# A change to a kernel

A Trainium2 kernel in raw Bass. Each change is traced through the code before it is run; then its result is given, and at the end why.

## The inputs

From the reference program:

~~~python
D_MODEL = 1024
BATCH = 1
SEQ = 1024
DEPTH = 1
GRID_W = 64
CTX_LEN = 256
MLA_HEADS = 8
QK_NOPE = 64
QK_ROPE = 32
V_HEAD = 64
Q_LORA = 384
KV_LORA = 256
Q_BLOCK = 128
ROPE_THETA = 10000.0
MLA_SCALE = (QK_NOPE + QK_ROPE) ** -0.5
M_HEADS = 4
M_DQK = 64
M_DV = 128
CHUNK = 128
N_EXPERTS = 32
TOP_K = 4
D_FF = 1024
SWIGLU_LIMIT = 7.0
SWIGLU_ALPHA = 1.702
MOE_BLOCK = 128
EPS = 1e-6
MLA_WIDTH = MLA_HEADS * V_HEAD
MLSTM_WIDTH = M_HEADS * M_DV
MIX_WIDTH = MLA_WIDTH + MLSTM_WIDTH
IN_SPLITS = (Q_LORA, KV_LORA, QK_ROPE, M_HEADS * M_DQK, M_HEADS * M_DQK, MLSTM_WIDTH, MLSTM_WIDTH, 4 * M_HEADS)
IN_WIDTH = sum(IN_SPLITS)
kernel_name = "hybrid_mla_mlstm_moe_dit_block"
_drawn_inputs = setup_inputs
def setup_inputs(seed: int = 0) -> dict:
    key = jax.random.key(seed)
    ks = jax.random.split(key, 24)
    L, D = DEPTH, D_MODEL
    nrm = lambda k, shape, scale: jax.random.normal(k, shape, jnp.float32) * scale
    gain = lambda k, shape: 1.0 + nrm(k, shape, 0.05)
    b_gates = (nrm(ks[9], (L, 4, M_HEADS), 0.3) + jnp.array([0.0, 3.0, 0.0, 3.0], jnp.float32)[None, :, None]).reshape(L, 4 * M_HEADS)
    return {
        "x": nrm(ks[0], (BATCH, SEQ, D), 1.0),
        "c": nrm(ks[1], (BATCH, D), 1.0),
        "ctx": nrm(ks[2], (BATCH, CTX_LEN, D), 1.0),
        "c_ctx": nrm(ks[3], (D,), 1.0),
        "w_mod": nrm(ks[4], (L, D, 6 * D), D ** -0.5),
        "b_mod": nrm(ks[5], (L, 6 * D), 0.01),
        "norm1_g": gain(ks[6], (L, D)),
        "w_in": nrm(ks[7], (L, D, IN_WIDTH), D ** -0.5),
        "b_gates": b_gates,
        "q_norm_g": gain(ks[8], (L, Q_LORA)),
        "w_uq": nrm(ks[10], (L, Q_LORA, MLA_HEADS * (QK_NOPE + QK_ROPE)), Q_LORA ** -0.5),
        "kv_norm_g": gain(ks[11], (L, KV_LORA)),
        "w_ukv": nrm(ks[12], (L, KV_LORA, MLA_HEADS * (QK_NOPE + V_HEAD)), KV_LORA ** -0.5),
        "m_norm_g": gain(ks[13], (L, MLSTM_WIDTH)),
        "w_out": nrm(ks[14], (L, MIX_WIDTH, D), MIX_WIDTH ** -0.5),
        "norm2_g": gain(ks[15], (L, D)),
        "router_w": nrm(ks[16], (L, D, N_EXPERTS), D ** -0.5),
        "router_b": nrm(ks[17], (L, N_EXPERTS), 0.01),
        "w_gu": nrm(ks[18], (L, N_EXPERTS, D, 2 * D_FF), D ** -0.5),
        "b_gu": nrm(ks[19], (L, N_EXPERTS, 2 * D_FF), 0.01),
        "w_down": nrm(ks[20], (L, N_EXPERTS, D_FF, D), D_FF ** -0.5),
        "b_down": nrm(ks[21], (L, N_EXPERTS, D), 0.01),
        "final_norm_g": gain(ks[22], (D,)),
    }
def setup_inputs(seed=0):
    import zlib
    import numpy as np
    out = dict(_drawn_inputs(seed))
    spreads = {}
    factors = {'q_norm_g': 6.347, 'router_b': 3.201, 'b_gu': 8.0, 'b_down': 8.0}
    for name, (base, spread) in spreads.items():
        noise = np.random.default_rng([zlib.crc32(name.encode()), seed]).standard_normal(out[name].shape)
        drawn = base * np.exp(spread * noise) if base else spread * noise
        out[name] = __import__('jax').numpy.asarray(drawn.astype(out[name].dtype))
    for name, factor in factors.items():
        out[name] = (out[name] * factor).astype(out[name].dtype)
    return out
~~~

## The kernel

This version passes the check below. Parts that the changes do not touch are left out, as marked.

~~~python
from contextlib import contextmanager
import numpy as np
import concourse.bass as bass
from concourse import mybir
F32 = mybir.dt.float32
F32R = mybir.dt.float32r
BF16 = mybir.dt.bfloat16
I32 = mybir.dt.int32
U32 = mybir.dt.uint32
ALU = mybir.AluOpType
ACT = mybir.ActivationFunctionType
AX = mybir.AxisListType
P = 128
# ... lines 14 to 17 left out
TX = SEQ // P
# ... lines 19 to 23 left out
MH, MQK, MV = 4, 64, 128
NE, TOPK, FF = 32, 4, 1024
# ... lines 26 to 39 left out
def semaphores(nc, phase):
    taken = []
    def sem(name):
        taken.append(nc.alloc_semaphore(f"{phase}_{name}"))
        return taken[-1]
# ... lines 45 to 47 left out
    def __init__(self, eng, sem, start=0):
        self.eng, self.sem, self.start, self.n = eng, sem, start, 0
    def done(self, ins):
        ins.then_inc(self.sem, 1)
        self.n += 1
        self.eng.wait_ge(self.sem, self.start + self.n)
class Memory:
# ... lines 55 to 58 left out
    def run(self, offset, items):
        out = []
        for name, shape, dt in items:
            out.append(self.at(name, shape, dt, offset))
            size = int(np.prod(shape[1:])) * (2 if dt == BF16 else 4)
            offset += -(-size // 32) * 32
        return out, offset
def phase_modulation(nc, a, m, PS):
    WIDE = 2 * D
    with semaphores(nc, "modulation") as sem:
        s_rows, s_id = sem("c_rows_in"), sem("ident_ready")
        s_cd, s_ct, s_exp = sem("mod_chain_dve"), sem("c_cols_ready"), sem("exp_ready")
        s_col, s_silu = sem("c_cols_kept"), sem("silu_ready")
        s_w = [sem(f"wmod_in{k}") for k in range(KD)]
        s_mm, s_kept, s_t = sem("mod_rows_done"), sem("mod_rows_kept"), sem("mod_rows_transposed")
        s_v, s_vt, s_ld = sem("vec_rows_in"), sem("vec_rows_transposed"), sem("loads_done")
        wch = [m.at(f"wmod{k}", [P, WIDE], F32, SB0 + 4608 + 8192 * k) for k in range(KD)]
        (crow, ccol, cexp, vrows, mrows), _ = m.run(m.R1, [
# ... lines 77 to 83 left out
        (m.x0, m.x1), _ = m.run(m.R1 + 32768 + 4 * KEYS + 8192, [("x0", [P, D], F32), ("x1", [P, D], F32)])
        with nc.Block() as block:
            @block.sync
            def _(sp):
                sp.dma_start(crow[0:KD, :], a["c"].rearrange("a (k p) -> (a k) p", p=P)).then_inc(s_rows, 16)
                sp.dma_start(crow[KD:2 * KD, :], a["c_ctx"].rearrange("(k p) -> k p", p=P)).then_inc(s_rows, 16)
# ... lines 90 to 98 left out
            def _(pool):
# ... lines 100 to 105 left out
            def _(dve):
                chain = Chain(dve, s_cd)
# ... lines 108 to 119 left out
                dve.wait_ge(s_mm, 1)
# ... lines 121 to 130 left out
            def _(pe):
                pe.wait_ge(s_id, 2)
                pe.wait_ge(s_rows, 32)
# ... lines 134 to 142 left out
                mm.then_inc(s_mm, 1)
# ... lines 144 to 148 left out
            def _(act):
# ... lines 150 to 160 left out
def phase_projection(nc, a, m, PS):
# ... lines 162 to 164 left out
    with semaphores(nc, "projection") as sem:
        s_ca, s_cd = sem("proj_chain_act"), sem("proj_chain_dve")
# ... lines 167 to 182 left out
        s_rows, s_kw, s_u, s_c = sem("gate_rows_stored"), sem("context_k_weighted"), sem("context_products_done"), sem("context_state_updated")
        m.s_bc = [sem(f"gate_rows_spread{b}") for b in range(4)]
        o_lat = SB0 + 4608 + 4 * (TX * MH * MV + NT * MH * (MV + 1) + NT * MH * MQK + 2 * SEQ)
        (wm,), end = m.run(o_lat, [("later_wmod", [P, KD, 512], F32)])
        assert end <= m.W
        (xn, bm), end = m.run(SB0 + 4608, [("xn", [P, D], F32), ("later_bmod", [P, TX, P], F32)])
        assert end <= SB0 + 4608 + 4 * TX * MH * MV
        hx = [m.at(f"hx{t}", [P, KD, P], F32, m.R1 + 4096 * t if t < 8 else m.R1 + 32768 + 4 * KEYS + 4096 * (t - 8)) for t in range(NT)]
        after_hx = m.R1 + 32768 + 4 * KEYS + 8192
        (junk, st, mraw, mrow0, mrow1), end = m.run(after_hx + 8192, [
# ... lines 193 to 196 left out
        (cqn, ckvn, krn, krt, selp, kw0, kw1), end = m.run(after_hx, [
# ... lines 198 to 200 left out
        (gg, gab, gln, ra, rwi, rem, rm, rws, mprev, rdec, m.qcol, m.dcol), end = m.run(m.wA_at, [
# ... lines 202 to 207 left out
        (m.mkT,), end = m.run(m.R1, [("mkT", [P, 2, SEQ], F32)])
        assert end <= m.R1 + 2 * 4096
        m.rowm, m.roww = [], []
        for b in range(4):
            (x, y), end = m.run(end, [(f"rowm{b}", [P, MH, P], F32), (f"roww{b}", [P, 2, P], F32)])
# ... lines 213 to 215 left out
        (cst0, cst1), end = m.run(m.R1 + 5 * 4096, [("cst0", [P, 2, MV + 1], F32), ("cst1", [P, 2, MV + 1], F32)])
# ... lines 217 to 236 left out
        with nc.Block() as block:
            @block.gpsimd
            def _(pool):
# ... lines 240 to 265 left out
            def _(sp):
# ... lines 267 to 291 left out
                for d in range(2):
                    dst = a["rowm"][:, d, :].rearrange("t (h n) -> h t n", n=P)
                    sp.dma_start(dst, rm[32 * d:32 * d + MH, :].rearrange("h (t n) -> h t n", n=P)).then_inc(s_rows, 16)
                    for e in range(2):
                        dst = a["roww"][:, d, e, :].rearrange("t (c n) -> c t n", n=P)
                        sp.dma_start(dst, rwi[32 * d + e:32 * d + MH:2, :].rearrange("c (t n) -> c t n", n=P)).then_inc(s_rows, 16)
                sp.wait_ge(s_rows, 6 * 16)
# ... lines 299 to 301 left out
            def _(act):
# ... lines 303 to 368 left out
            def _(dve):
# ... lines 370 to 532 left out
            def _(pe):
# ... lines 534 to 650 left out
def phase_mlstm(nc, a, m, PS):
# ... lines 652 to 654 left out
    with semaphores(nc, "mlstm") as sem:
        s_cd = sem("mlstm_chain_dve")
# ... lines 657 to 659 left out
        (m.hsum,), end = m.run(m.W, [("hsum", [P, TX, MH * MV], F32)])
        (ptt0, ptt1, ewt0, ewt1, qw0, qw1, other, small), end = m.run(end, [
# ... lines 662 to 665 left out
        m.early, m.early_end = m.run(m.early_at, [
# ... lines 667 to 686 left out
        with nc.Block() as block:
            @block.sync
            def _(sp):
# ... lines 690 to 698 left out
            def _(pool):
# ... lines 700 to 713 left out
            def _(act):
# ... lines 715 to 726 left out
            def _(dve):
                c = Chain(dve, s_cd)
# ... lines 729 to 759 left out
            def _(pe):
# ... lines 761 to 796 left out
def phase_attention(nc, a, m, PS):
# ... lines 798 to 805 left out
    with semaphores(nc, "attention") as sem:
# ... lines 807 to 813 left out
        s_s, s_mx, s_nt, s_nh, s_nl = sem("scores_done"), sem("max_ready"), sem("max_transposed"), sem("max_hi"), sem("max_lo")
# ... lines 815 to 818 left out
        (m.w_out,), m.after_w_out = m.run(SB0 + 4608 + 4 * TX * MH * MV, [("w_out", [P, KD, D], F32)])
        base = m.W + 4 * TX * MH * MV
        items, end = m.run(base, [
            ("attnT", [P, HEADS // 2, SEQ], F32), ("qTh0", [DQ + 1, SEQ], F32R), ("qTh1", [DQ + 1, SEQ], F32R),
            ("qTl0", [DQ + 1, SEQ], F32R), ("qTl1", [DQ + 1, SEQ], F32R), ("kTl1", [DQ + 1, KEYS], F32R)])
        m.attnT, qTh0, qTh1, qTl0, qTl1, kTl1 = items
        assert end <= m.early_at
        items, end = m.run(m.early_end, [
# ... lines 827 to 829 left out
        negmax, acc0, pair_i, qraw, rtmp, msv, msln = items
# ... lines 831 to 833 left out
        (kTh0, kTh1, kTl0), end = m.run(m.R1, [
            ("kTh0", [DQ + 1, KEYS], F32R), ("kTh1", [DQ + 1, KEYS], F32R), ("kTl0", [DQ + 1, KEYS], F32R)])
        (probT, acc1, vall), at_end = m.run(end, [("probT", [P, NT, HALF], F32), ("acc1", [P, HALF], F32), ("vall", [P, NT, HEADS, VH], F32)])
# ... lines 837 to 840 left out
        (v0, v1, ones), _ = m.run(m.after_w_out, [("v0", [P, NT, VH], F32), ("v1", [P, NT, VH], F32), ("ones", [P, VH], F32)])
        qTh, qTl, kTh, kTl, v, wqh, wkh = (qTh0, qTh1), (qTl0, qTl1), (kTh0, kTh1), (kTl0, kTl1), (v0, v1), (wq0, wq1), (wk0, wk1)
        m.w_lo = m.at("w_lo", [P, KD, D], F32R, SB0 + 4608 + 4 * TX * MH * MV)
        m.w_hi = [m.at(f"w_hi{k}", [P, D], F32R, SB0 + 4608 + 4096 * k if k < 4 else 205472 + 4096 * (k - 4)) for k in range(KD)]
        m.W_EARLY = 3
        o_cq = SB0 + 4608 + 4 * (TX * MH * MV + NT * MH * (MV + 1) + NT * MH * MQK + 2 * SEQ)
        m.out_early, m.out_early_end = m.run(o_cq, [
# ... lines 848 to 865 left out
        with nc.Block() as block:
            @block.sync
            def _(sp):
# ... lines 869 to 892 left out
            def _(pool):
# ... lines 894 to 914 left out
                pool.memset(ones[:, :], 1.0).then_inc(s_cs, 1)
                heads(pool, body)
            @block.scalar
            def _(act):
# ... lines 919 to 989 left out
            def _(dve):
# ... lines 991 to 1013 left out
                def maxima(h, lo, hi):
                    for u in range(lo, hi):
                        dve.wait_ge(s_s, h * NQ + (u + 1))
                        dve.tensor_reduce(negmax[:, u:u + 1], flat[:, 0:KEYS], AX.X, ALU.max, negate=True).then_inc(s_mx, 1)
# ... lines 1018 to 1094 left out
            def _(pe):
                def project_q(h, j):
                    pe.wait_ge(s_rot, h + 1)
                    if not (isinstance(h, int) and h == 0):
                        pe.wait_ge(s_mx, h * NQ)
# ... lines 1100 to 1119 left out
                def scores(h, j, u):
# ... lines 1121 to 1125 left out
                    else:
                        pe.wait_ge(s_mx, h * NQ + u)
# ... lines 1128 to 1130 left out
                def max_rows(h, half):
                    pe.wait_ge(s_mx, h * NQ + NQ // 2 * (half + 1))
# ... lines 1133 to 1162 left out
                def output_rows(h, half):
# ... lines 1164 to 1166 left out
                    mm = pe.matmul(PS[VH:P, O0, :], ones[:, :], acc[half][:, :], start=True, stop=True)
# ... lines 1168 to 1173 left out
                project_v(3)
                for u in range(NQ):
                    scores(0, 0, u)
                    if u < NT - 4:
                        project_v(u + 4)
                    if u == 5:
                        max_rows(0, 0)
                pe.wait_ge(s_v, NT)
                pe.wait_ge(s_cs, 3)
                def body(h, j, more):
                    if more:
                        project_q(h + 1, 1 - j)
                    max_rows(h, 1)
                    if not (isinstance(h, int) and h == 0):
                        output_rows(h - 1, 1)
                    for n in range(4):
                        key_scores(h, j, n)
                    if more:
                        project_k(h + 1, 1 - j)
                    for n in range(4, NT):
                        key_scores(h, j, n)
                    todo = [(0, i) for i in range(NT // 2)] + [(None, n) for n in range(NT, NST)] + [(1, i) for i in range(NT // 2)]
                    slot = {0: 0, 2: 1, 5: 2, 8: 3, 10: 4, 13: 5, 16: 6, 18: 7}
                    for n, (half, which) in enumerate(todo):
                        if n == 8:
                            output_rows(h, 0)
                        if more and n in slot:
                            scores(h + 1, 1 - j, slot[n])
                        if more and n == 12:
                            max_rows(h + 1, 0)
                        if half is None:
                            key_scores(h, j, which)
                        else:
                            weigh(h, j, half, which)
                heads(pe, body)
                output_rows(HEADS - 1, 1)
def phase_output(nc, a, m, PS):
    with semaphores(nc, "output") as sem:
        s_pad, s_bi, s_bp = sem("padding_rows_stored"), sem("expert_biases_in"), sem("expert_bias_parts")
        s_x = [sem("x_in0"), sem("x_in1")]
        s_cd, s_sel = sem("out_chain_dve"), sem("group_selector_ready")
        s_wh, s_wl = sem("w_out_hi_ready"), sem("w_out_lo_ready")
        s_tc, s_ch, s_cl = sem("mlstmT_in_psum"), sem("catT_hi_ready"), sem("catT_lo_ready")
        s_mm, s_x2 = sem("mixed_projected"), sem("residual_ready")
        s_ssq, s_xv, s_xr = sem("x2_square_sum"), sem("x2_variance"), sem("x2_rstd_raw")
        s_h2, s_th, s_tha, s_thd = sem("h2_ready"), sem("h2T_in_psum"), sem("h2T_lo_kept"), sem("h2T_hi_kept")
# ... lines 1220 to 1225 stand in the diff
        assert end <= m.W
        h2T = m.at("h2T", [P, KD, P], F32, m.W + 8 * TX * MH * MV + 4096)
        items, end = m.run(m.W + 8 * TX * MH * MV + 12288, [
            ("h20", [P, D], F32), ("h21", [P, D], F32), ("x20", [P, D], F32), ("x21", [P, D], F32), ("junk2", [P, D], F32),
            ("catTh0", [P, KD, P], F32R), ("catTh1", [P, KD, P], F32R), ("catTl0", [P, KD, P], F32R), ("catTl1", [P, KD, P], F32R),
            ("xst", [P, 8], F32)])
        h20, h21, x20, x21, junk, ch0, ch1, cl0, cl1, xst = items
        xt, x2, h2, catTh, catTl = (x0, x1), (x20, x21), (h20, h21), (ch0, ch1), (cl0, cl1)
        BC, KEPT = 768, 198176
        (bias_f, bhi), end = m.run(end, [("bias_f", [96, 2 * FF + D], F32), ("bhi", [96, BC], BF16)])
# ... lines 1236 to 1241 stand in the diff
        with nc.Block() as block:
            @block.sync
            def _(sp):
                for g in range(3):
                    sp.dma_start(bias_f[32 * g:32 * g + 32, 0:2 * FF], a["b_gu"].rearrange("l e n -> (l e) n")).then_inc(s_bi, 16)
                    sp.dma_start(bias_f[32 * g:32 * g + 32, 2 * FF:], a["b_down"].rearrange("l e n -> (l e) n")).then_inc(s_bi, 16)
                sp.wait_ge(s_z, 1)
                sp.dma_start(acc[TX], junk[:, :]).then_inc(s_pad, 16)
# ... lines 1250 to 1264 stand in the diff
                pool.memset(junk[:, :], 0.0).then_inc(s_z, 1)
                pool.wait_ge(s_z, 1)
                for g in range(4):
                    pool.tensor_copy(selg[32 * g:32 * g + NE, :], m.ident[32 * g:32 * g + NE, 32 * g:32 * g + NE]).then_inc(s_sel, 1)
                    pool.wait_ge(s_sel, g + 1)
                pool.wait_ge(s_bi, 96)
                for lo in range(0, 2 * FF + D, BC):
                    cols = slice(lo, lo + BC)
                    c.done(pool.tensor_copy(bhi[:, :], bias_f[:, cols]))
                    c.done(pool.tensor_copy(m.bias3[0:32, cols], bhi[0:32, :]))
                    c.done(pool.tensor_tensor(bias_f[:, cols], bias_f[:, cols], bhi[:, :], ALU.subtract))
                    c.done(pool.tensor_copy(bhi[:, :], bias_f[:, cols]))
                    c.done(pool.tensor_copy(m.bias3[32:64, cols], bhi[32:64, :]))
                    c.done(pool.tensor_tensor(bias_f[:, cols], bias_f[:, cols], bhi[:, :], ALU.subtract))
                    c.done(pool.tensor_copy(m.bias3[64:96, cols], bias_f[64:96, cols]))
            @block.scalar
            def _(act):
                act.preload_act_table_set("natural_log_exp_and_others")
                def cat_hi(t, j):
                    act.activation(catTh[j][:, 0:4, :], m.attnT[:, :, t * P:(t + 1) * P], ACT.Copy)
                    act.wait_ge(s_tc, t + 1)
                    for k in range(4):
                        ins = act.activation(catTh[j][:, 4 + k, :], PS[:, 7, k * P:(k + 1) * P], ACT.Copy, scale=m.cols[:, R_MN + k:R_MN + k + 1])
                    ins.then_inc(s_ch, 1)
                def h2t(t):
                    act.wait_ge(s_th, t + 1)
                    act.activation(h2T[:, 0:4, :], PS[:, 4, :].rearrange("p (k n) -> p k n", k=4), ACT.Copy).then_inc(s_tha, 1)
                def square(t, j):
                    act.wait_ge(s_x2, t + 1)
                    act.activation(junk[:, :], x2[j][:, :], ACT.Square, accum_out=xst[:, 0:1]).then_inc(s_ssq, 1)
                    act.wait_ge(s_xv, t + 1)
                    act.activation(xst[:, 3:4], xst[:, 1:2], ACT.Ln).then_inc(s_ln, 1)
                    act.wait_ge(s_ln, t + 1)
                    act.activation(xst[:, 2:3], xst[:, 3:4], ACT.Exp, scale=-0.5).then_inc(s_xr, 1)
                cat_hi(0, 0)
                for k in range(m.W_EARLY, KD):
                    act.activation(whi[k][:, :], m.w_out[:, k, :], ACT.Copy).then_inc(s_wh, 1)
                act.wait_ge(s_pad, 32)
                for t in range(TX + 1):
                    j = t % 2
                    if t >= 1:
                        square(t - 1, 1 - j)
                    if t + 1 < TX:
                        if t >= 1:
                            act.wait_ge(s_mm, t)
                        cat_hi(t + 1, 1 - j)
                    if t >= 1:
                        h2t(t - 1)
            @block.vector
            def _(dve):
                c = Chain(dve, s_cd)
                def newton(v, r, tmp):
                    c.done(dve.tensor_tensor(tmp, r, r, ALU.mult))
                    c.done(dve.tensor_tensor(tmp, tmp, v, ALU.mult))
                    c.done(dve.tensor_scalar(tmp, tmp, -0.5, 1.5, ALU.mult, ALU.add))
                    c.done(dve.tensor_tensor(r, r, tmp, ALU.mult))
                def cat_lo(t, j):
                    dve.wait_ge(s_ch, t + 1)
                    dve.tensor_tensor(catTl[j][:, 0:4, :], m.attnT[:, :, t * P:(t + 1) * P], catTh[j][:, 0:4, :].bitcast(F32), ALU.subtract)
                    for k in range(4):
                        ins = dve.scalar_tensor_tensor(out=catTl[j][:, 4 + k, :], in0=PS[:, 7, k * P:(k + 1) * P], scalar=m.cols[:, R_MN + k:R_MN + k + 1],
                                                       in1=catTh[j][:, 4 + k, :].bitcast(F32), op0=ALU.mult, op1=ALU.subtract)
                    ins.then_inc(s_cl, 1)
                def h2t(t):
                    dve.wait_ge(s_th, t + 1)
                    dve.tensor_copy(h2T[:, 4:8, :], PS[:, 5, :].rearrange("p (k n) -> p k n", k=4)).then_inc(s_thd, 1)
                def parts(t):
                    dve.wait_ge(s_lp, t + 1)
                    dve.tensor_copy(part[:, :], PS[:, 6, 0:P]).then_inc(s_lpk, 1)
# ... lines 1334 to 1339 stand in the diff
                        dve.wait_ge(s_x[j], 8 * (t - j))
                        dve.wait_ge(s_sx[j], 8 * (t - j))
                        dve.wait_ge(s_sh[j], 8 * (t - j))
                    ps = PS[:, 2 * j:2 * j + 2, :].rearrange("p b n -> p (b n)")
                    c.done(dve.tensor_tensor(x2[j][:, :], ps, g1bc[:, :], ALU.mult))
                    dve.tensor_tensor(x2[j][:, :], x2[j][:, :], xt[j][:, :], ALU.add).then_inc(s_x2, 1)
                def second_norm(t, j):
                    dve.wait_ge(s_ssq, t + 1)
                    dve.tensor_scalar(xst[:, 1:2], xst[:, 0:1], 1.0 / D, EPS, ALU.mult, ALU.add).then_inc(s_xv, 1)
                    dve.wait_ge(s_xr, t + 1)
                    newton(xst[:, 1:2], xst[:, 2:3], xst[:, 4:5])
                    c.done(dve.scalar_tensor_tensor(out=h2[j][:, :], in0=x2[j][:, :], scalar=xst[:, 2:3], in1=s2bc[:, :], op0=ALU.mult, op1=ALU.mult))
                    dve.tensor_tensor(h2[j][:, :], h2[j][:, :], sh2bc[:, :], ALU.add).then_inc(s_h2, 1)
                cat_lo(0, 0)
                for k in range(m.W_EARLY, KD):
                    dve.wait_ge(s_wh, k - m.W_EARLY + 1)
                    dve.tensor_tensor(wlo[:, k, :], m.w_out[:, k, :], whi[k][:, :].bitcast(F32), ALU.subtract).then_inc(s_wl, 1)
                c.done(dve.scalar_tensor_tensor(out=s2bc[:, :], in0=s2bc[:, :], scalar=1.0, in1=n2bc[:, :], op0=ALU.add, op1=ALU.mult))
                for t in range(TX + 1):
                    j = t % 2
                    if t >= 1:
                        residual(t - 1, 1 - j)
                    if t >= 2:
                        parts(t - 2)
                    if t >= 1:
                        second_norm(t - 1, 1 - j)
                    if t >= 2:
                        logits(t - 2)
                    if t + 1 < TX:
                        cat_lo(t + 1, 1 - j)
                    if t >= 1:
                        h2t(t - 1)
                parts(TX - 1)
                logits(TX - 1)
            @block.tensor
            def _(pe):
                def mlstm_transposes(t):
                    if t > 0:
                        pe.wait_ge(s_ch, t)
                        pe.wait_ge(s_cl, t)
                    for k in range(4):
                        tr = pe.transpose(PS[:, 7, k * P:(k + 1) * P], m.hsum[:, t, k * P:(k + 1) * P], m.ident[:, :])
                    tr.then_inc(s_tc, 1)
                def project(t, j, k):
                    if t == 0 and k >= m.W_EARLY:
                        pe.wait_ge(s_wl, k - m.W_EARLY + 1)
                    for n in range(2):
# ... lines 1387 to 1399 left out
                def logit_parts(t):
# ... lines 1401 to 1404 left out
                    else:
                        pe.wait_ge(s_lgd, t)
                    for k in range(KD):
                        g = k % 4
                        mm = pe.matmul(PS[32 * g:32 * g + NE, 6, 0:P], rw[:, k, :], h2T[:, k, :], start=(k < 4), stop=(k >= 4))
                    mm.then_inc(s_lp, 1)
                def logits(t):
                    pe.wait_ge(s_lpk, t + 1)
                    pe.matmul(PS[:, 6, P:P + NE], part[:, :], selg[:, :], start=True, stop=True).then_inc(s_lg, 1)
                mlstm_transposes(0)
                for t in range(TX):
                    j = t % 2
                    pe.wait_ge(s_ch, t + 1)
                    pe.wait_ge(s_cl, t + 1)
                    if t >= 2:
                        pe.wait_ge(s_x2, t - 1)
                    for k in range(KD):
                        if t >= 2 and k == 1:
                            logit_parts(t - 2)
                        if t >= 2 and k == 4:
                            logits(t - 2)
                        if t + 1 < TX and k == 5:
                            mlstm_transposes(t + 1)
                        mm = project(t, j, k)
                    mm.then_inc(s_mm, 1)
                    if t >= 1:
                        h2_transposes(t - 1, 1 - j)
                logit_parts(TX - 2)
                logits(TX - 2)
                h2_transposes(TX - 1, 1)
                logit_parts(TX - 1)
                logits(TX - 1)
NW = 12
NBLK = 64
GRID_W = 256
def expert_weights(a, m):
    w, end = m.run(SB0 + 4608, [(f"w{c}", [P, 2048], F32) for c in range(NW)])
    wv = [t.rearrange("p (k g n) -> p k g n", k=2, g=2) for t in w]
    gu_src = a["w_gu"].rearrange("l e (k p) (g j n) -> (l e) j p k g n", p=P, g=2, j=2)
    dn_src = a["w_down"].rearrange("l e (k p) n -> (l e) p k n", p=P)
    def load(sp, e, c, signal):
        if c < 8:
            for g in range(2):
                src = gu_src[e, c // 4][:, 2 * (c % 4):2 * (c % 4) + 2, g, :]
                sp.dma_start(wv[c][:, :, g, :], src).then_inc(signal, 16)
        else:
            src = dn_src[e][:, 2 * (c - 8):2 * (c - 8) + 2, :]
            sp.dma_start(w[c].rearrange("p (k n) -> p k n", k=2), src).then_inc(signal, 16)
    return w, end, load
# ... lines 1454 to 1470 stand in the diff
            ("codei", [P, TK], I32), ("coli", [P, TK], I32), ("lanei", [P, TK], I32),
            ("colf", [P, TK], F32), ("lanef", [P, TK], F32),
# ... lines 1473 to 1479 stand in the diff
            ("tokens", [P, NBLK], I32), ("gates", [P, NBLK], F32), ("table", [P, NBLK + NE + 1], I32), ("esel", [96, NBLK], BF16)])
        m.xg = m.at("xg", [P, D], F32, m.free + 4 * P * FF // P)
        CH = 2
        iota = grid[:, 0:P]
        tok1, pmod, pad1, lane = grid[:, P:P + TX], grid[:, 136:137], grid[:, 137:138], grid[:, 138:139]
# ... lines 1485 to 1497 stand in the diff
            @block.scalar
            def _(act):
                act.wait_ge(s_top, 1)
                act.activation(gt[:, :, :], gt[:, :, :], ACT.Exp).then_inc(s_exp, 1)
                for t in range(TX):
                    js = slice(TOPK * t, TOPK * t + TOPK)
                    act.wait_ge(s_cs, t // CH + 1)
                    act.activation(pairs[:, js, 0, :], colsel[:, js, :], ACT.Copy, scale=tok1[:, t:t + 1]).then_inc(s_tp, 1)
                act.preload_act_table_set("silu_and_others")
            @block.tensor
            def _(pe):
                pe.wait_ge(s_mask, 1)
                pe.matmul(PS[:, 0, 0:TX * NE], upper[:, :], mask[:, :, :], start=True, stop=True)
                pe.matmul(PS[:, 1, 0:TX * NE], ones[:, :], mask[:, :, :], start=True, stop=True).then_inc(s_cum, 1)
                for c in range(TX // CH):
                    pe.wait_ge(s_pair, c + 1)
                    pe.wait_ge(s_tp, CH * c + CH)
                    if c == TX // CH - 1:
                        pe.matmul(PS[:, 3, 0:NBLK], ones[0:NE, :], cmp_t[:, :], start=True, stop=True).then_inc(s_blk, 1)
                    for j in range(TOPK * CH * c, TOPK * CH * (c + 1)):
                        mm = pe.matmul(PS[:, 2, 0:2 * NBLK], rowsel[:, j, :], pairs[:, j, :, :], start=(j == 0), stop=(j == TK - 1))
                mm.then_inc(s_tab, 1)
            @block.vector
            def _(dve):
# ... lines 1522 to 1541 stand in the diff
                chain.done(dve.tensor_tensor(gt[:, :, :], gt[:, :, :], bc(gsum[:, :].unsqueeze(2), [P, TX, TOPK]), ALU.mult))
                dve.wait_ge(s_cum, 1)
                dve.memset(zeros[:, :], 0.0)
                chain.done(dve.memset(tot[:, 0, :], 0.0))
                for t in range(TX):
                    chain.done(dve.tensor_tensor(tot[:, t + 1, :], tot[:, t, :], PS[:, 1, t * NE:(t + 1) * NE], ALU.add))
                chain.done(dve.tensor_scalar(nbi[:, :], tot[:, TX, :], float(P - 1), None, ALU.add))
                chain.done(dve.tensor_scalar(nbi[:, :], nbi[:, :], 7, None, ALU.arith_shift_right))
                chain.done(dve.tensor_copy(nb[:, :], nbi[:, :]))
                chain.done(dve.tensor_scalar(nb[:, :], nb[:, :], 1.0, None, ALU.max))
                chain.done(dve.tensor_tensor_scan(b1[:, :], nb[:, :], zeros[:, :], 0.0, ALU.add, ALU.add))
                dve.tensor_tensor(rank[:, :, :], PS[:, 0, 0:TX * NE].rearrange("p (t e) -> p t e", e=NE), tot[:, 0:TX, :], ALU.add)
                chain.done(dve.tensor_tensor(b0[:, :], b1[:, :], nb[:, :], ALU.subtract))
                chain.done(dve.scalar_tensor_tensor(out=rank[:, :, :], in0=bc(b0[:, :].unsqueeze(1), [P, TX, NE]), scalar=float(P),
                                                    in1=rank[:, :, :], op0=ALU.mult, op1=ALU.add))
                chain.done(dve.tensor_tensor(ohc.rearrange("p (t k) e -> p t k e", k=TOPK), oh.rearrange("p (t k) e -> p t k e", k=TOPK),
                                             bc(rank[:, :, :].unsqueeze(2), [P, TX, TOPK, NE]), ALU.mult))
                chain.done(dve.tensor_reduce(code[:, :], ohc[:, :, :], AX.X, ALU.add))
                chain.done(dve.tensor_copy(codei[:, :], code[:, :]))
                dve.tensor_scalar(coli[:, :], codei[:, :], 7, None, ALU.arith_shift_right)
                chain.done(dve.tensor_scalar(lanei[:, :], codei[:, :], P - 1, None, ALU.bitwise_and))
                dve.tensor_copy(colf[:, :], coli[:, :])
                chain.done(dve.tensor_copy(lanef[:, :], lanei[:, :]))
                for c in range(TX // CH):
                    n, js = TOPK * CH, slice(TOPK * CH * c, TOPK * CH * (c + 1))
                    if c == TX // CH - 1:
                        chain.done(dve.tensor_tensor(b1d[:, :], b1[0:NE, :], m.ident[0:NE, 0:NE], ALU.mult))
                        chain.done(dve.tensor_reduce(b1c[:, :], b1d[:, :], AX.X, ALU.add))
                        dve.tensor_scalar(cmp_t[:, :], grid[0:NE, 0:NBLK], b1c[:, 0:1], None, ALU.is_ge)
                    dve.tensor_tensor(colsel[:, js, :], bc(grid[:, 0:NBLK].unsqueeze(1), [P, n, NBLK]),
                                      bc(colf[:, js].unsqueeze(2), [P, n, NBLK]), ALU.is_equal).then_inc(s_cs, 1)
                    dve.tensor_tensor(rowsel[:, js, :], bc(iota.unsqueeze(1), [P, n, P]), bc(lanef[:, js].unsqueeze(2), [P, n, P]), ALU.is_equal)
                    dve.wait_ge(s_cs, c + 1)
                    dve.tensor_tensor(pairs[:, js, 1, :], colsel[:, js, :],
                                      bc(gt.rearrange("p t k -> p (t k)")[:, js].unsqueeze(2), [P, n, NBLK]), ALU.mult).then_inc(s_pair, 1)
                chain.done(dve.tensor_scalar(used[:, :], b0[:, :], float(NW), float(-NW), ALU.mult, ALU.add))
                chain.done(dve.tensor_scalar(used[:, :], used[:, :], 0.0, None, ALU.max))
                dve.tensor_copy(m.table[:, NBLK:NBLK + NE], used[:, :])
                dve.tensor_copy(m.table[:, NBLK + NE:NBLK + NE + 1], b1[:, NE - 1:NE])
                dve.wait_ge(s_blk, 1)
                chain.done(dve.tensor_scalar(blk[:, :], PS[:, 3, 0:NBLK], float(NE - 1), None, ALU.min))
                dve.tensor_copy(m.table[:, 0:NBLK], blk[:, :])
                dve.tensor_scalar(m.esel[:, :], blk[0:96, :], pmod[0:96, :], None, ALU.is_equal)
                dve.wait_ge(s_tab, 1)
                chain.done(dve.tensor_scalar(empty[:, :], PS[:, 2, 0:NBLK], 0.0, None, ALU.is_equal))
                chain.done(dve.scalar_tensor_tensor(out=tokf[:, :], in0=empty[:, :], scalar=pad1, in1=PS[:, 2, 0:NBLK],
                                                    op0=ALU.mult, op1=ALU.add))
                dve.tensor_scalar(m.tokens[:, :], tokf[:, :], -1.0, None, ALU.add).then_inc(s_tok, 1)
                chain.done(dve.tensor_copy(m.gates[:, :], PS[:, 2, NBLK:2 * NBLK]))
def phase_experts(nc, a, m, PS):
    H = FF // 2
    SLOTS = 4
    ALPHA = 1.702
    G0, DN, TR = 0, 4, 6
    nc.clear_and_free_semaphores(RELEASED)
    nc.all_engine_barrier()
    RELEASED.clear()
    with semaphores(nc, "experts") as sem:
        s_w = [sem(f"weights_in{c}") for c in range(NW)]
        s_hi, s_lo, s_used, s_gb = sem("chunk_hi_ready"), sem("chunk_lo_ready"), sem("chunks_used"), sem("g2_rows_in")
        s_xg, s_sc = sem("rows_gathered"), sem("rows_added")
        s_step, s_yf, s_pc, s_cd = sem("indirect_dma_may_start"), sem("y_free"), sem("index_copied"), sem("expert_chain_dve")
        s_sel, s_g, s_sg = sem("selector_ready"), sem("gate_clamped"), sem("silu_ready")
        s_h, s_tp, s_eh, s_el = sem("hidden_ready"), sem("transposed"), sem("transpose_hi_kept"), sem("transpose_lo_kept")
        s_bias, s_y = sem("selector_used"), sem("y_ready")
        w = m.expert_w
        items, end = m.run(SB0 + 4608 + NW * 8192, [(f"wh{c}", [P, 2048], F32R) for c in range(SLOTS)] + [(f"wl{c}", [P, 2048], F32R) for c in range(SLOTS)]
                           + [("xTh", [P, KD, P], F32R), ("xTl", [P, KD, P], F32R), ("hTh", [P, FF // P, P], F32R),
                              ("idxg", [P, 1], I32), ("idxs", [P, 1], I32), ("gcol", [P, 1], F32), ("sel", [96, P], BF16)])
        wh, wl = items[:SLOTS], items[SLOTS:2 * SLOTS]
        xTh, xTl, hTh, idxg, idxs, gcol, sel = items[2 * SLOTS:]
        assert end <= 198176
        (hTl,), end = m.run(m.free, [("hTl", [P, FF // P, P], F32R)])
        xg = m.xg
        (hid, gc, sgm, g2bc), end = m.run(end + 4 * D, [
# ... lines 1617 to 1619 left out
        (rows, outs, fgain, sqj, ss, var, rs, rt, lg), end = m.run(SB0 + 4608, [
            ("rows", [P, TX, D], F32), ("outs", [P, TX, D], F32), ("fgain", [P, D], F32), ("sqj", [P, D], F32),
            ("ss", [P, TX], F32), ("var", [P, TX], F32), ("rs", [P, TX], F32), ("rt", [P, TX], F32), ("lg", [P, TX], F32)])
        assert end <= SB0 + 4608 + NW * 8192
# ... lines 1624 to 1628 left out
        y = m.at("y", [P, D], F32, SB0 + 512)
# ... lines 1630 to 1638 left out
        with nc.Block() as block:
            @block.sync
            def _(sp):
                sp.dma_start(g2bc[:, :], a["mod"][0:1, M_G2:M_G2 + D].to_broadcast([P, D])).then_inc(s_gb, 16)
                for c in range(NW):
                    sp.sem_inc(s_w[c], 32 if c < 8 else 16)
                with sp.Fori(1, NE) as e:
                    used = sp.value_load(m.table[0:1, bass.ds(e + T_B, 1)], min_val=0, max_val=NW * (NBLK - 2))
                    for c in range(NW):
                        sp.wait_ge(s_lo, used + (c + 1))
                        m.load_weights(sp, e, c, s_w[c])
# ... lines 1650 to 1663 left out
            def _(pool):
# ... lines 1665 to 1696 left out
            def _(pe):
# ... lines 1698 to 1712 left out
                with pe.Fori(0, n) as i:
# ... lines 1714 to 1716 left out
                    def step(c, kk):
                        if kk == 0:
                            pe.wait_ge(s_lo, i * NW + (c + 1))
                        if c < 8:
                            mm = product(G0 + 2 * (c // 4), xT, 2 * (c % 4) + kk, c % SLOTS, kk, c % 4 == 3 and kk == 1)
                        else:
                            mm = product(DN, hT, 2 * (c - 8) + kk, c % SLOTS, kk, c == NW - 1 and kk == 1)
# ... lines 1724 to 1771 left out
            def _(act):
# ... lines 1773 to 1787 left out
                with act.Fori(0, n) as i:
                    e = expert(act, i)
                    e1 = expert(act, i + 1)
                    def this(*cs):
                        for c in cs:
                            split(c, e, i * NW + (c + 1 - SLOTS))
                    def following(c):
                        split(c, e1, i * NW + (c + 1 + NW - SLOTS))
# ... lines 1796 to 1834 left out
            def _(dve):
# ... lines 1836 to 1841 left out
                def split(c, done):
                    dve.wait_ge(s_hi, done)
                    dve.tensor_tensor(wl[c % SLOTS][:, :], w[c % NW][:, :], wh[c % SLOTS][:, :].bitcast(F32), ALU.subtract).then_inc(s_lo, 1)
# ... lines 1845 to 1852 left out
                with dve.Fori(0, n) as i:
                    chain = Chain(dve, s_cd, 3 * i)
                    def this(*cs):
                        for c in cs:
                            split(c, i * NW + (c + 1))
                    def hidden(j):
                        dve.wait_ge(s_used, i * NW + (4 * j + 4))
# ... lines 1860 to 1883 left out
                    dve.wait_ge(s_used, i * NW + NW)
# ... lines 1885 to 1889 left out
                dve.wait_ge(s_lo, n * NW + SLOTS)
# ... lines 1891 to 1897 left out
SB0 = 16512
def build_program(nc, a, last=9):
# ... lines 1900 to 1906 left out
    (m.ident, m.cols, m.s1x, m.s1c, m.csilu, m.eps, m.bgates, m.cs_tab, m.sn_tab), end = m.run(SB0, [
# ... lines 1908 to 1911 left out
    assert end <= SB0 + 4608
    (m.og, m.vaug, m.mk, m.mqT, m.cqT, m.ckvT, m.g16), end = m.run(SB0 + 4608, [
# ... lines 1914 to 1917 left out
    (m.wB,), m.wA_at = m.run(end, [("w_latents", [P, KD, C_MQ + MH * MV], F32)])
    (m.wA,), m.R1 = m.run(m.wA_at, [("w_mixer", [P, KD, C_O - C_MQ + 16], F32)])
# ... lines 1920 to 1926 left out
def rope_tables():
# ... lines 1928 to 1933 left out
    cs = np.concatenate([np.ones((CTX, ROPE), np.float32), np.concatenate([cos, cos], 1)])
# ... lines 1935 to 1938 left out
def index_constants():
    grid = np.zeros((P, GRID_W), np.float32)
    lane = np.arange(P, dtype=np.float32)
    grid[:, 0:P] = lane[None, :]
    grid[:, P:P + TX] = 1 + lane[:, None] + P * np.arange(TX, dtype=np.float32)[None, :]
    grid[:, P + TX], grid[:, P + TX + 1], grid[:, P + TX + 2] = lane % NE, SEQ + 1 + lane, lane
    return grid
# ... lines 1946 to 1948 left out
def kernel(**inputs):
# ... lines 1950 to 1957 left out
    given["grid"] = index_constants()
    for name, v in given.items():
# ... lines 1960 to 1965 left out
~~~

## The check

Each version is built for the chip and then run in the instruction-level simulator with its race detector on. The run must end, and the outputs must be finite and agree with the reference within bounds. A version can fail by a data race, a semaphore race, a deadlock, NaN or inf, wrong values, a read of memory that it has not written, or a refusal by the build. The simulator fills memory that was never written with NaN and refuses most reads of bytes that still belong to an earlier tile.

## Change 1, to the kernel above

~~~diff
--- before.py
+++ after.py
@@ -1220,6 +1220,9 @@
         s_lp, s_lpk, s_lg, s_lgd = sem("logit_parts_in_psum"), sem("logit_parts_kept"), sem("logits_in_psum"), sem("logits_kept")
         s_sx, s_sh = [sem("x2_stored0"), sem("x2_stored1")], [sem("h2_stored0"), sem("h2_stored1")]
         s_z, s_ln = sem("zero_rows_set"), sem("x2_log_ready")
+        s_mx = sem("top_values_ready")
+        m.s_grid, m.s_w0 = nc.alloc_semaphore("index_constants_in"), nc.alloc_semaphore("first_expert_in")
+        m.s_rows = s_sx + s_sh
         g1bc, s2bc, sh2bc, n2bc, rw, rbbc, x0, x1 = m.out_early
         whi, wlo = m.w_hi, m.w_lo
         (selg, part), end = m.run(m.out_early_end, [("selg", [P, NE], F32), ("part", [P, P], F32)])
@@ -1236,6 +1239,9 @@
         assert end <= KEPT, end
         (m.bias3, m.logits), end = m.run(KEPT, [("bias3", [96, 2 * FF + D], BF16), ("logits", [P, TX, NE], F32)])
         assert end <= 205472, end
+        m.expert_w, after_w, m.load_weights = expert_weights(a, m)
+        (m.grid,), m.after_grid = m.run(after_w, [("grid", [P, GRID_W], F32)])
+        (m.mx, m.ix), _ = m.run(SB0 + 512 + 224 + 64, [("mx", [P, TX, 8], F32), ("ix", [P, TX, 8], U32)])
         xsrc = a["x"].rearrange("b (t p) d -> (b t) p d", p=P)
         acc = a["acc"].rearrange("(t p) d -> t p d", p=P)
         h2d = a["h2"].rearrange("(t p) d -> t p d", p=P)
@@ -1250,15 +1256,21 @@
                 sp.dma_start(h2d[TX], junk[:, :]).then_inc(s_pad, 16)
                 for t in range(TX):
                     j = t % 2
+                    if t == TX - 1:
+                        sp.wait_ge(s_mm, TX)
+                        sp.dma_start(m.grid[:, :], a["grid"][:, 0:GRID_W]).then_inc(m.s_grid, 16)
+                        m.load_weights(sp, 0, 0, m.s_w0)
                     sp.wait_ge(s_x2, t + 1)
                     if t + 2 < TX:
                         sp.dma_start(xt[j][:, :], xsrc[t + 2]).then_inc(s_x[j], 16)
                     sp.dma_start(acc[t], x2[j][:, :]).then_inc(s_sx[j], 16)
+                    if t == TX - 1:
+                        for c in range(1, 3):
+                            m.load_weights(sp, 0, c, m.s_w0)
                     sp.wait_ge(s_h2, t + 1)
                     sp.dma_start(h2d[t], h2[j][:, :]).then_inc(s_sh[j], 16)
-                for j in range(2):
-                    sp.wait_ge(s_sx[j], 16 * TX // 2)
-                    sp.wait_ge(s_sh[j], 16 * TX // 2)
+                for c in (3, 4, 5, 9, 10, 11):
+                    m.load_weights(sp, 0, c, m.s_w0)
             @block.gpsimd
             def _(pool):
                 c = Chain(pool, s_bp)
@@ -1334,6 +1346,10 @@
                 def logits(t):
                     dve.wait_ge(s_lg, t + 1)
                     dve.tensor_tensor(m.logits[:, t, :], PS[:, 6, P:P + NE], rbbc[:, :], ALU.add).then_inc(s_lgd, 1)
+                    dve.wait_ge(s_lgd, t + 1)
+                    dve.max(out=m.mx[:, t, :], in_=m.logits[:, t, :]).then_inc(s_mx, 1)
+                    dve.wait_ge(s_mx, t + 1)
+                    dve.max_index(out=m.ix[:, t, :], in_max=m.mx[:, t, :], in_values=m.logits[:, t, :])
                 def residual(t, j):
                     dve.wait_ge(s_mm, t + 1)
                     if t >= 2:
@@ -1454,17 +1470,17 @@
 def phase_route(nc, a, m, PS):
     TK = TX * TOPK
     with semaphores(nc, "route") as sem:
-        s_grid, s_cd, s_w0 = sem("index_constants_in"), sem("route_chain_dve"), sem("first_expert_in")
+        s_cd = sem("route_chain_dve")
         s_top, s_exp = sem("top_logits_ready"), sem("gate_exps_ready")
         s_mask, s_cum = sem("mask_ready"), sem("ranks_in_psum")
         s_pair, s_tab = sem("pair_codes_ready"), sem("tables_in_psum")
         s_cs, s_tp = sem("column_selectors_ready"), sem("token_pairs_ready")
         s_cmp, s_blk, s_tok = sem("block_ends_compared"), sem("block_experts_in_psum"), sem("tokens_ready")
         m.s_first = nc.alloc_semaphore("first_rows_gathered")
-        m.expert_w, after_w, m.load_weights = expert_weights(a, m)
-        items, end = m.run(after_w, [
-            ("grid", [P, GRID_W], F32), ("ones", [P, P], F32), ("upper", [P, P], F32),
-            ("mx", [P, TX, 8], F32), ("ix", [P, TX, 8], U32), ("gt", [P, TX, TOPK], F32), ("gsum", [P, TX], F32),
+        grid, mx, ix = m.grid, m.mx, m.ix
+        items, end = m.run(m.after_grid, [
+            ("ones", [P, P], F32), ("upper", [P, P], F32),
+            ("gt", [P, TX, TOPK], F32), ("gsum", [P, TX], F32),
             ("ixf", [P, TX, TOPK], F32), ("oh", [P, TK, NE], F32), ("ohc", [P, TK, NE], F32),
             ("mask", [P, TX, NE], F32), ("rank", [P, TX, NE], F32), ("tot", [P, TX + 1, NE], F32),
             ("nb", [P, NE], F32), ("b1", [P, NE], F32), ("b0", [P, NE], F32), ("code", [P, TK], F32),
@@ -1473,7 +1489,7 @@
             ("rowsel", [P, TK, P], F32), ("colsel", [P, TK, NBLK], F32), ("pairs", [P, TK, 2, NBLK], F32),
             ("b1d", [NE, NE], F32), ("b1c", [NE, 1], F32), ("cmpT", [NE, NBLK], F32), ("nbi", [P, NE], I32), ("blk", [P, NBLK], F32), ("tokf", [P, NBLK], F32), ("empty", [P, NBLK], F32),
             ("zeros", [P, NE], F32), ("used", [P, NE], F32)])
-        (grid, ones, upper, mx, ix, gt, gsum, ixf, oh, ohc, mask, rank, tot, nb, b1, b0, code, codei, coli, lanei,
+        (ones, upper, gt, gsum, ixf, oh, ohc, mask, rank, tot, nb, b1, b0, code, codei, coli, lanei,
          colf, lanef, rowsel, colsel, pairs, b1d, b1c, cmp_t, nbi, blk, tokf, empty, zeros, used) = items
         assert end <= 198176
         (m.tokens, m.gates, m.table, m.esel), m.free = m.run(205472, [
@@ -1485,13 +1501,16 @@
         with nc.Block() as block:
             @block.sync
             def _(sp):
-                sp.dma_start(grid[:, :], a["grid"]).then_inc(s_grid, 16)
-                for c in range(NW):
-                    m.load_weights(sp, 0, c, s_w0)
-                sp.wait_ge(s_grid, 16)
-                sp.wait_ge(s_w0, 8 * 32 + 4 * 16)
+                for c in (6, 7, 8):
+                    m.load_weights(sp, 0, c, m.s_w0)
+                for s in m.s_rows:
+                    sp.wait_ge(s, 16 * TX // 2)
+                sp.wait_ge(m.s_grid, 16)
+                sp.wait_ge(m.s_w0, 8 * 32 + 4 * 16)
             @block.gpsimd
             def _(pool):
+                for s in m.s_rows:
+                    pool.wait_ge(s, 16 * TX // 2)
                 pool.wait_ge(s_tok, 1)
                 pool.indirect_dma_start(out=m.xg[:, :], out_offset=None, in_=a["h2"],
                                         in_offset=bass.IndirectOffsetOnAxis(ap=m.tokens[:, 0:1], axis=0)).then_inc(m.s_first, 16)
@@ -1522,20 +1541,16 @@
                 chain = Chain(dve, s_cd)
                 def bc(ap, shape):
                     return ap.to_broadcast(shape)
-                for t in range(TX):
-                    ins = dve.max(out=mx[:, t, :], in_=m.logits[:, t, :])
-                chain.done(ins)
-                for t in range(TX):
-                    ins = dve.max_index(out=ix[:, t, :], in_max=mx[:, t, :], in_values=m.logits[:, t, :])
-                chain.done(ins)
                 dve.tensor_tensor(gt[:, :, :], mx[:, :, 0:TOPK], bc(mx[:, :, 0:1], [P, TX, TOPK]), ALU.subtract).then_inc(s_top, 1)
                 chain.done(dve.tensor_copy(ixf[:, :, :], ix[:, :, 0:TOPK]))
-                dve.wait_ge(s_grid, 16)
+                dve.wait_ge(m.s_grid, 16)
                 dve.memset(ones[:, :], 1.0)
                 dve.tensor_scalar(upper[:, :], iota, lane, None, ALU.is_gt)
                 chain.done(dve.tensor_tensor(oh[:, :, :], bc(grid[:, 0:NE].unsqueeze(1), [P, TK, NE]),
                                              bc(ixf.rearrange("p t k -> p (t k)").unsqueeze(2), [P, TK, NE]), ALU.is_equal))
-                dve.tensor_reduce(mask[:, :, :], oh.rearrange("p (t k) e -> p t e k", k=TOPK), AX.X, ALU.add).then_inc(s_mask, 1)
+                o4, h4 = oh.rearrange("p (t k) e -> p t k e", k=TOPK), ohc.rearrange("p (t k) e -> p t k e", k=TOPK)
+                chain.done(dve.tensor_tensor(h4[:, :, 0:2, :], o4[:, :, 0:2, :], o4[:, :, 2:4, :], ALU.add))
+                dve.tensor_tensor(mask[:, :, :], h4[:, :, 0, :], h4[:, :, 1, :], ALU.add).then_inc(s_mask, 1)
                 dve.wait_ge(s_exp, 1)
                 chain.done(dve.tensor_reduce(gsum[:, :], gt[:, :, :], AX.X, ALU.add))
                 chain.done(dve.reciprocal(gsum[:, :], gsum[:, :]))
~~~

### Trace

**Step 1. Hunks in order.**
- Output phase, semaphores: adds `s_mx`, allocates `m.s_grid` and `m.s_w0`, keeps `m.s_rows = s_sx + s_sh`.
- Output phase, layout: `expert_weights` moves here. `m.grid` is placed after the weights, and `mx`/`ix` at SB0+800.
- Output SP: the grid and chunk 0 load after `s_mm` 8, chunks 1 and 2 after the last x2 store is issued, chunks 3, 4, 5, 9, 10, 11 after the last h2 store. The closing waits on `s_sx` and `s_sh` are removed.
- Output DVE `logits`: adds `max` and `max_index` per tile.
- Route layout: drops grid, mx and ix from the list, which now starts at `m.after_grid`.
- Route SP: loads chunks 6, 7, 8, then waits for rows, grid and weights. Route Pool waits for rows.
- Route DVE: the top-k loops are removed, it waits on `m.s_grid`, and the mask is built by two adds through `ohc`.

**Step 2. Addresses of the early chunks.** SB0 + 4608 = 21120, so chunk c lies at 21120 + 8192c. Chunks 0 and 1 are 21120..37504, which is `w_hi[0..3]`. Chunks 2 to 5 are 37504..70272, exactly `w_lo`/`w_out`. Chunks 6 to 8 are 70272..94848, chunks 9 to 11 are 94848..119424, and the grid is 119424..120448.
PE reads whi and wlo up to `project(7, ...)`, and `mm.then_inc(s_mm, 1)` follows. TensorE matmuls complete in program order according to the Trainium skill's TensorE page, so `sp.wait_ge(s_mm, TX)` covers all those reads. The DVE and ACT accesses to whi come before `s_wl`, on which PE waited. Chunks 0 to 5 are ordered.

**Step 3. Do chunks 9 to 11 or the grid hit live data?** m.W is bounded by printed asserts. The items end at W + 45056 + 20480 + 16384 + 32 = W + 81952. Adding bias_f (12288) and bhi (1536) gives W + 95776 ≤ 198176, so W ≤ 102400.
`hsum` is W..W+16384 and `attnT` is W+16384..W+32768. The grid's end at 120448 is below W+32768 for any W ≥ 87680. Their last reads feed `s_ch`/`s_cl` 8 or are PE transposes, all before `s_mm` 8.

**Step 4. Are `selg` and `part` inside chunk 9?** They are still used by `parts(7)` and `logits(7)`, after `s_h2` 8. `out_early` starts at o_cq = 21120 + 4·(4096+5160+2560+2048) = 76576. If it held four D rows, rw, rbbc, x0 and x1 it would take 25728 bytes, and `part` would end at 102944. That contradicts `assert end <= m.W` with W ≤ 102400.
Without x0 and x1 the size is 17536, and `part` ends at 94752, just below chunk 9 at 94848. The two 4096-byte gaps at W+32768 and W+40960 around `h2T` would fit x0 and x1. The deciding list is left out. The deferral of chunks 6, 7 and 8 agrees with the second reading, so no fault rests on this step.

**Step 5. `mx` and `ix` at 17312..17824.** This lies after ident (512 bytes), 224 bytes presumably of `cols`, and two 32-byte rows. What follows is `csilu`, eps, gates and rope tables, and no printed output line reads those. The sizes are left out. In the experts phase `y` reuses this area, but only after route has read mx and ix.

**Step 6. New DVE ops.** `s_lgd` t+1 is waited before `max`, and `s_mx` t+1 before `max_index`, so both read-after-write pairs are guarded. Operands are SBUF F32 with 8 values, as in the removed code. Each t has its own slice. The last `max_index` carries no increment, and its reader is in the next block on DVE. What the block's end does for that is not printed.

**Step 7. Mask.** `h4[0:2] = o4[0:2] + o4[2:4]`, then mask = h4[0] + h4[1], the sum of four one-hots. `chain.done` stands between them. `ohc` is rewritten later from `oh` and rank. The values equal the old reduce.

**Step 8. Semaphore totals.** `s_grid` gets one DMA: 16. `m.s_w0` gets chunks 0,1,2 + 3,4,5,9,10,11 + 6,7,8: all twelve once, 8·32 + 4·16 = 320, matching the wait. Each `s_sx`/`s_sh` gets four stores, 64 = 16·TX//2. No clear of output semaphores is printed in route before those waits; the clear of RELEASED stands in the experts phase. No deadlock shows.

**Step 9. Who replaces the removed waits on the stores?** The output block formerly ended with SP waiting for `s_sx[j]` and `s_sh[j]` = 64, so x2 and h2 were free before route started. Now SP leaves with `dma_start(h2d[7], h2[1])` and others possibly unfinished. `residual(7, 1)` waits only for 8·(7−1) = 48 on the j = 1 semaphores, three stores. The fourth is seen by nobody in that block.
In route, SP and Pool wait for `m.s_rows`. DVE waits on `m.s_grid`, `s_exp`, `s_cum`, `s_cs`, `s_blk`, `s_tab` and its chain. ACT and PE wait only on DVE's, ACT's and PE's signals. None descends from `m.s_rows`. The grid DMA was issued before the last stores, and the DMA page states that completion is not FIFO per issuing engine, so `s_grid` 16 proves nothing about them.

**Step 10. Does route's DVE write those buffers?** Layout from 120448: ones and upper end at 121472, gt/gsum/ixf 121760, oh/ohc 129952, mask/rank 132000, tot 133152, nb/b1/b0/code 133664, codei/coli/lanei 134048, colf/lanef 134304. `rowsel` is 134304..150688, `colsel` 150688..158880, `pairs` 158880..175264.
`h21` is W+49152..W+53248, and `x21` is W+57344..W+61440. W ranges from 94752 (reading of step 4) to 102400, so `h21` starts between 143904 and 151552 and ends between 148000 and 155648. Every position is within rowsel/colsel. `x21` lies within 152096..163840, in colsel/pairs.
At c = 0 DVE writes colsel 150688..152736. Rowsel trips c = 2 and 3 cover 142496..150688, and colsel is filled by c = 3. So DVE overwrites bytes that the last `h2d[7]` and `acc[7]` stores read, with no wait between.

**Step 11. Could the block boundary close it?** Its implementation is not printed. An engine barrier orders engines, while a DMA is complete only at its full semaphore count, as the DMA page says. SP's last act in the output block is issuing weight loads, and its row waits come only inside the route block, parallel to DVE. Nothing printed closes this.

**Step 12. Weighing.** Loads, totals, mask and top-k hold on the printed lines. The met fault is the unordered pair: DMA reads of `h2[1]`/`x2[1]` against DVE writes of `rowsel`/`colsel`/`pairs`. A race detector working from orderings should report it before any value can differ. The remaining doubt is whether the block's end waits for outstanding DMAs. The forecast is a data race.

Verdict before the run: it fails with a data race (chance of passing: 22 in 100).

### Result

The version failed with a data race.

~~~text
RaceCondition: Single-core race (core 0)
WRITE(colsel_7844) without proper synchronization with prior op READ(h21_6557) that updates output_h2_stored1 to 64, but this WRITE only waited on output_h2_stored1 >= 48 since its last clear or decrement (1 increments before that are not counted). The prior op is SDMA packets on HWDGE queue of SP (qSPDynamicHW) engines 0,1,2,3,4,5,6,7,8,9,10,11,12,13,14,15 (#184 on engine 0).
Prior Instruction I-6642 :  SP DMACopy wait:S[output_h2_ready]>=8 out=[dt.float32@h2_dram_set+917504:[[1024, 128], [1, 1024]]] in=[dt.float32@h21_6557_set:[[1024, 128], [1, 1024]]] queue=qSPDynamicHW mode=Copy oob_is_err=True cce_op=AluOpType.bypass single_packet=False ant_dge_precooked=True  update:S[output_h2_stored1]+=16
Current Instruction I-8018 : DVE TensorTensor wait:S[route_route_chain_dve]>=27 out=[dt.float32@colsel_7844_set:[[2048, 128], [1, 512]]] in=[dt.float32@grid_6582_set:[[256, 128], [0, 8], [1, 64]], dt.float32@colf_7841_set:[[32, 128], [1, 8], [0, 64]]] op=AluOpType.is_equal  update:S[route_column_selectors_ready]++1
~~~

## Trying a fix

Step 9 found this unordered pair and step 10 the overlap. The message's `h21_6557` is `h2[1]`; its +917504 is 7·128·1024, so `h2d[7]`; 48 is `residual(7, 1)`'s `8 * (t - j)`; `colsel_7844`, 8 by 64, is the c = 0 write.

~~~diff
--- before.py
+++ after.py
@@ -1578,4 +1578,6 @@
                 dve.tensor_copy(colf[:, :], coli[:, :])
                 chain.done(dve.tensor_copy(lanef[:, :], lanei[:, :]))
+                for s in m.s_rows:
+                    dve.wait_ge(s, 16 * TX // 2)
                 for c in range(TX // CH):
                     n, js = TOPK * CH, slice(TOPK * CH * c, TOPK * CH * (c + 1))
~~~

DVE now waits for 64 on all four store semaphores before its first `colsel` or `rowsel` write; ACT's `pairs` writes follow through `s_cs`. The stores need nothing from route, so no cycle arises, and no space changes. Earlier route writes end at 134304, below `h20` at 139808 if W is at least 94752. The remaining risk is a hidden later fault, such as semaphore clearing or the unprinted lists; early-chunk overlaps would likely have been reported first. Chance of passing: 86 in 100.

The patched version passed the check.

The run confirms that the added waits close the reported race; the patched version was not run on a chip. This cures the fault and gives up only overlap of the selector work with the last stores. The same waits at the start of route's DVE body would also order them. "8 by 64" fits every trip; chain value 27 picks c = 0. "Earlier route writes end at 134304" is false: `nbi` and `zeros` lie at 175680..176704, above `x21`.

## Why change 1 failed

Before the change, SP's closing waits for `16 * TX // 2` on `s_sx[j]` and `s_sh[j]` protected these buffers. The rule is the Trainium skill's DMA page's: only the full semaphore count shows that a DMA has finished, and completion is not FIFO per issuing engine.

On a chip the overwrite is possible as well and would store selector values as h2 rows that the gathers read; not run.

The trace in hindsight. The forecast of a data race was right, and steps 9 and 10 decided it. Step 6 is loose in calling the operands F32 with 8 values: `ix` is U32, and each `m.logits` slice holds 32 values.

Steps 4 and 5 rest on left-out lists, and step 10's range for W uses step 4's reading. The message narrows it: overlap with the first `colsel` chunk needs W + 53248 > 150688, so W > 97440. It also settles step 11: the boundary between the blocks did not count as the missing store wait. The same gap named for `x2[1]` is likely but not in the message; the patched version closes it by waiting for all four semaphores. The doubts about `selg`/`part`, `mx`/`ix` and the last `max_index` produced no failure in the patched version.

To carry over. When end-of-block waits on DMA stores are moved so that the next phase can start early, list every engine that writes over the stored buffers in the new phase and check that each such write is ordered after a wait for the full count, by the engine's own wait or through another engine's signal, as ACT's `pairs` writes are through `s_cs`.
